# A change to a kernel

A Trainium2 kernel in Tile. Each change is traced through the code before it is run; then its result is given, and at the end why.

## The inputs

From the reference program:

~~~python
D_MODEL = 1024
BATCH = 1
SEQ = 256
DEPTH = 1
DEC_BATCH = 1
DEC_SEQ = 1024
PAST_LEN = 512
GRID_W = 64
D_MIX = D_MODEL
CHUNK = 128
N_DIR = 2
EPS = 1e-6
SSD_INNER = D_MIX // 2
SSD_HEAD_DIM = 64
SSD_HEADS = SSD_INNER // SSD_HEAD_DIM
SSD_GROUPS = 2
SSD_STATE = 128
SSD_CONV = 5
SSD_CONV_DIM = SSD_INNER + 2 * SSD_GROUPS * SSD_STATE
SGU_DIM = D_MIX // 4
SGU_HEADS = 4
SGU_HEAD_DIM = SGU_DIM // SGU_HEADS
S5_DIM = D_MIX // 4
S5_GROUP_CH = 16
S5_GROUPS = S5_DIM // S5_GROUP_CH
S5_STATE = 64
D_FF = 4 * D_MODEL
OFF_Z = 0
OFF_XBC = OFF_Z + SSD_INNER
OFF_DT = OFF_XBC + SSD_CONV_DIM
OFF_SGU = OFF_DT + N_DIR * SSD_HEADS
OFF_S5 = OFF_SGU + 2 * SGU_DIM
IN_DIM = OFF_S5 + S5_DIM
kernel_name = 'hybrid_ssd_sgu_s5_diffusion_step'
_first_inputs = setup_inputs
_narrow_inputs = setup_inputs
~~~

The reference program's inputs, by name, type and shape:

~~~text
x_prompt: float32 [1, 256, 1024]
x_sample: float32 [1, 1024, 1024]
state_ssd: float32 [1, 1, 2, 8, 64, 128]
state_s5_re: float32 [1, 1, 2, 16, 64]
state_s5_im: float32 [1, 1, 2, 16, 64]
c: float32 [1, 1024]
c_ctx: float32 [1024]
ada_w: float32 [1, 1024, 6144]
ada_b: float32 [1, 6144]
norm1_g: float32 [1, 1024]
norm2_g: float32 [1, 1024]
w_in: float32 [1, 1024, 2320]
ssd_conv_w: float32 [1, 5, 1024]
ssd_conv_b: float32 [1, 1024]
ssd_dt_bias: float32 [1, 2, 8]
ssd_a_log: float32 [1, 2, 8]
ssd_d: float32 [1, 8]
ssd_norm_g: float32 [1, 512]
sgu_norm_g: float32 [1, 256]
sgu_w: float32 [1, 4, 128, 128]
sgu_b: float32 [1, 4, 128]
s5_lambda_re: float32 [1, 2, 16, 64]
s5_lambda_im: float32 [1, 2, 16, 64]
s5_log_dt: float32 [1, 2, 16]
s5_b_re: float32 [1, 16, 64, 16]
s5_b_im: float32 [1, 16, 64, 16]
s5_c_re: float32 [1, 16, 16, 64]
s5_c_im: float32 [1, 16, 16, 64]
s5_d: float32 [1, 256]
s5_glu_w: float32 [1, 256, 256]
s5_glu_b: float32 [1, 256]
w_out: float32 [1, 1024, 1024]
ffn_w1: float32 [1, 1024, 4096]
ffn_w2: float32 [1, 4096, 1024]
final_norm_g: float32 [1024]
~~~

## The kernel

This version passes the check below. Parts that the changes do not touch are left out, as marked.

~~~python
import math
from contextlib import ExitStack, contextmanager
import numpy as np
import concourse.bass as bass
import concourse.tile as tile
from concourse import mybir
from concourse._compat import with_exitstack
F32 = mybir.dt.float32
F32R = mybir.dt.float32r
ACT = mybir.ActivationFunctionType
ALU = mybir.AluOpType
PSUM = bass.MemoryType.PSUM
DRAM = bass.MemoryType.DRAM
D = 1024
KD = 8
NCTX = 256
NLAT = 1024
NT = NCTX + NLAT
# ... lines 19 to 22 left out
XW = 1284
JP = 163
# ... lines 25 to 33 left out
def trunk_kernel(ctx: ExitStack, tc: tile.TileContext, I, O):
    nc = tc.nc
    V, S, G, T = nc.vector, nc.scalar, nc.gpsimd, nc.tensor
    def load(dst, src, eng=None):
        (eng or nc.sync).dma_start(out=dst, in_=src)
    def f32(ap):
        return ap.bitcast(F32)
    def tt(out, a, b, op, eng=V):
        eng.tensor_tensor(out=out, in0=a, in1=b, op=op)
    def stt(out, a, sc, b, op0, op1):
        V.scalar_tensor_tensor(out=out, in0=a, scalar=sc, in1=b, op0=op0, op1=op1)
    def act(out, in_, func, **kw):
        S.activation(out=out, in_=in_, func=func, **kw)
# ... lines 47 to 56 left out
    cst = ctx.enter_context(tc.tile_pool(name="cst", bufs=1))
    dram = ctx.enter_context(tc.tile_pool(name="dram", bufs=1, space=DRAM))
    big = ctx.enter_context(tc.tile_pool(name="big", bufs=1))
    wp = ctx.enter_context(tc.tile_pool(name="wp", bufs=2))
# ... lines 61 to 63 left out
    y_d = dram.tile([512, NT], F32, name="y_d")
# ... lines 65 to 73 left out
    pk1 = cst.tile([128, PK1_N], F32, name="pk1")
    load(pk1, I["pk1"])
    pk2 = cst.tile([128, PK2_N], F32, name="pk2")
    def field(name, pk3=None):
        t, tab = (pk1, PK1) if name in PK1 else (pk2, PK2) if name in PK2 else (pk3, PK3)
        o, shape = tab[name]
        n = int(np.prod(shape))
        v = t[:, o:o + n]
        if len(shape) == 2:
            v = v.rearrange("p (a b) -> p a b", a=shape[0])
        return v
    cT, adab, g1 = field("cT"), field("adab"), field("g1")
    g2, gf, ident, tri = field("g2"), field("gf"), field("ident"), field("tri")
    convw, convb, ssdg, sgug = field("convw"), field("convb"), field("ssdg"), field("sgug")
    glub, dtb, alog, dcol = field("glub"), field("dtb"), field("alog"), field("dcol")
    ones = cst.tile([128, 128], F32, name="ones")
    G.memset(ones, 1.0)
    epst = cst.tile([128, 1], F32, name="epst")
    G.memset(epst, EPS)
# ... lines 93 to 98 left out
    nega = cst.tile([128, 16], F32, name="nega")
    ps = ctx.enter_context(tc.tile_pool(name="ps", bufs=1, space=PSUM))
    psw = [None]
    @contextmanager
    def banks(name):
        with tc.tile_pool(name=name, bufs=1, space=PSUM) as psw[0]:
            yield
    psA = ExitStack()
    psA.enter_context(banks("psA"))
    def bank(tag, bufs=1):
        return (psw[0] if tag[0] == "w" else ps).tile([128, 512], F32, tag=tag, name=f"ps_{tag}", bufs=bufs)
    sc = cst.tile([128, 8, 32], F32, name="sc")
    V.memset(sc, 0.0)
    th = cst.tile([128, 8, 2], F32, name="thc")
    act(th, cT, ACT.Tanh, scale=0.5)
    stt(th, th, 1.0, cT, ALU.add, ALU.mult)
    V.tensor_scalar(out=sc[:, :, 0:2], in0=th, scalar1=0.5, scalar2=None, op0=ALU.mult)
    hi = [None] * 3
    lo = [None] * 3
    def big_tiles(t):
        n = TILES[t][1]
        hi[t] = big.tile([128, KD, n], F32R, tag=f"hi{t}", name=f"hi{t}")
        lo[t] = big.tile([128, KD, n], F32R, tag=f"lo{t}", name=f"lo{t}")
    def adaln(q, wtile, W=1024):
        n = W // 4
        J = n // 128
        pa = bank("ad")[:, 0:n]
        for k in range(8):
            w = wtile()
            load(w, I["ada_w"][k * 128:(k + 1) * 128, q * W:(q + 1) * W])
            for i in range(4):
                T.matmul(pa[32 * i:32 * i + 32, :], lhsT=sc[:, k, :],
                         rhs=w[:, i * n:(i + 1) * n], start=(k == 0), stop=(k == 7))
            if k < 7:
                yield
        rw = cst.tile([128, 256], F32, tag="adar", name="adar", bufs=1)[:, 0:n]
        S.copy(rw, pa)
        pt = bank("ad")[:, 0:n]
        for j in range(J):
            T.transpose(pt[:, j * 128:(j + 1) * 128], rw[:, j * 128:(j + 1) * 128], ident)
        cs = slice(q * 4 * J, (q + 1) * 4 * J)
        tt(mod[:, cs, :].rearrange("p (i j) s -> p i j s", i=4),
           pt.rearrange("p (j i z) -> p i j z", j=J, i=4)[:, :, :, 0:2],
           adab[:, cs].rearrange("p (i j) -> p i j", i=4).unsqueeze(3).to_broadcast([128, 4, J, 2]),
           ALU.add)
        yield
# ... lines 145 to 152 stand in the diff
        for j in range(nb):
            for i, q in enumerate(sq):
                T.matmul(p[:, j:j + 1], lhsT=q[:, j * 128:(j + 1) * 128], rhs=ones[:, 0:1],
                         start=(i == 0), stop=(i == len(sq) - 1))
        rstd(p[:, 0:nb], rt, d)
        p = bank(tag, bufs)
# ... lines 159 to 165 stand in the diff
        wh = wp.tile([128, 8, 128], F32R, tag="wh", name="wh", bufs=2)
        wl = wp.tile([128, 8, 128], F32R, tag="wl", name="wl", bufs=2)
        split(wh, wl, raw)
        return wh, wl
    def mm3(out, wh, wl, xh, xl, nk):
        for k in range(nk):
            T.matmul(out, lhsT=wh(k), rhs=xh(k), start=(k == 0), stop=False)
            T.matmul(out, lhsT=wh(k), rhs=xl(k), start=False, stop=False)
            T.matmul(out, lhsT=wl(k), rhs=xh(k), start=False, stop=(k == nk - 1))
    def proj_tile(t, w):
        p = bank("mm", 2)
        n = TILES[t][1]
        mm3(p[:, :n], lambda k: w[0][:, k, :], lambda k: w[1][:, k, :],
            lambda k: hi[t][:, k, :], lambda k: lo[t][:, k, :], KD)
        return p[:, :n]
    evp = ctx.enter_context(tc.tile_pool(name="evp", bufs=1))
    pcv = ctx.enter_context(tc.tile_pool(name="pcv", bufs=1))
    p1 = ctx.enter_context(tc.tile_pool(name="p1", bufs=1))
    def xbt(name, shape, dt=F32):
        return p1.tile(shape, dt, tag="xb", name=name, bufs=2)
    def cvt(name, shape, dt=F32):
        return pcv.tile(shape, dt, tag="cv", name=name, bufs=2)
    def ev(name, dt=F32):
        return evp.tile([128, 512], dt, tag="ev", name=name, bufs=7)
    BLK = [(t, o) for t in range(3) for o in range(0, TILES[t][1], 256)]
# ... lines 191 to 200 stand in the diff
        t, o = BLK[i]
        sq = []
        for j in range(4):
# ... lines 204 to 213 stand in the diff
            x = xb_[i][:, k]
            stt(x, x, gs1[:, k, s:s + 1], r, ALU.mult, ALU.mult)
            act(h, x, ACT.Identity, bias=mod[:, k, s:s + 1])
# ... lines 217 to 223 stand in the diff
            for _ in adaln(q, lambda: stage.pop(0)):
                pass
        stt(gs1, mod[:, 8:16, :], 1.0, g1.unsqueeze(2).to_broadcast([128, 8, 2]), ALU.add, ALU.mult)
    s5h0, s5dd = field("h0"), field("s5dd")
    s5rho = cst.tile([128, 16], F32, name="s5rho")
    s5fin = cst.tile([128, 2, 2, 8], F32, name="s5fin")
    def s5_tables(pool, tmp):
        def tl(name, shape=(128, 16)):
            return tmp.tile(list(shape), F32, name=name)
        R = {}
        c = pool.tile([128, 2, 8, 16], F32, name="s5c")
        bb = pool.tile([128, 2, 2, 8, 16], F32, name="bb")
        pwy = pool.tile([128, 2, 8, 2, 9], F32, name="pwy")
        pwx = pool.tile([128, 2, 8, 2, 8], F32, name="pwx")
        el = pool.tile([128, 2, 16, 17], F32, name="el")
        eh = pool.tile([128, 2, 16, 9], F32, name="eh")
        pk3 = tmp.tile([128, PK3_N], F32, name="pk3")
        load(pk3, I["pk3"])
        lre, lim, st = field("lamre", pk3), field("lamim", pk3), tl("step")
# ... lines 243 to 248 stand in the diff
        mag = tl("mag")
        act(mag, xr_, ACT.Exp)
        k = tl("kk")
        V.tensor_scalar(out=k, in0=xi, scalar1=1.0 / TWO_PI, scalar2=MAGIC, op0=ALU.mult, op1=ALU.add)
        V.tensor_scalar(out=k, in0=k, scalar1=-MAGIC, scalar2=None, op0=ALU.add)
        for cc in (PI_HI, PI_MID, PI_LO):
            stt(xi, k, -cc, xi, ALU.mult, ALU.add)
        PI_F = float(np.nextafter(np.float32(math.pi), np.float32(0)))
        V.tensor_scalar(out=xi, in0=xi, scalar1=-PI_F, scalar2=PI_F, op0=ALU.max, op1=ALU.min)
        xc = tl("xc_")
        V.tensor_scalar(out=xc, in0=xi, scalar1=math.pi / 2, scalar2=None, op0=ALU.is_gt)
        V.tensor_scalar(out=xc, in0=xc, scalar1=-TWO_PI, scalar2=math.pi / 2, op0=ALU.mult, op1=ALU.add)
        tt(xc, xc, xi, ALU.add)
        V.tensor_scalar(out=xc, in0=xc, scalar1=-PI_F, scalar2=PI_F, op0=ALU.max, op1=ALU.min)
        ph = tmp.tile([128, 2, 16], F32, name="ph")
        act(ph[:, 0], xc, ACT.Sin)
        act(ph[:, 1], xi, ACT.Sin)
        lb = tmp.tile([128, 2, 16], F32, name="lb")
        for i in range(2):
            tt(lb[:, i], ph[:, i], mag, ALU.mult)
        t1, t2 = tl("t1_"), tl("t2_")
        tt(t1, lre, lre, ALU.mult)
        tt(t2, lim, lim, ALU.mult)
        tt(t1, t1, t2, ALU.add)
        inv = tl("inv")
        V.reciprocal(out=inv, in_=t1)
        nr = tl("nr")
        V.tensor_scalar(out=nr, in0=lb[:, 0], scalar1=-1.0, scalar2=None, op0=ALU.add)
        cf = tmp.tile([128, 2, 16], F32, name="cf")
        tt(t1, nr, lre, ALU.mult)
        tt(t2, lb[:, 1], lim, ALU.mult)
        tt(t1, t1, t2, ALU.add)
        tt(cf[:, 0], t1, inv, ALU.mult)
        tt(t1, lb[:, 1], lre, ALU.mult)
        tt(t2, nr, lim, ALU.mult)
        tt(t1, t1, t2, ALU.subtract)
        tt(cf[:, 1], t1, inv, ALU.mult)
        ta = tmp.tile([128, 2, 8, 16], F32, name="ta_")
        tb = tmp.tile([128, 2, 8, 16], F32, name="tb_")
        for d in range(2):
            cfr = [cf[:, i, d * 8:(d + 1) * 8].unsqueeze(2).to_broadcast([128, 8, 16]) for i in range(2)]
            cmul(bb[:, 0, d], bb[:, 1, d], cfr[0], cfr[1], b[:, 0], b[:, 1], ta[:, 0], tb[:, 0], V)
        V.tensor_copy(out=c[:, 0], in_=c0[:, 0])
        V.tensor_scalar(out=c[:, 1], in0=c0[:, 1], scalar1=-1.0, scalar2=None, op0=ALU.mult)
        pw = tmp.tile([128, 2, 16, 9], F32, name="pw")
# ... lines 294 to 310 left out
        act(s5rho, xr_, ACT.Exp, scale=8.0)
# ... lines 312 to 316 left out
        for i in range(3):
            dst = el[:, :, :, 1] if i == 2 else u[1 + i]
            cmul(dst[:, 0], dst[:, 1], src[:, 0], src[:, 1], src[:, 0], src[:, 1], g1_, g2_, G)
            src = dst
        for tab, top in ((el, 16), (eh, 8)):
            G.memset(tab[:, 0, :, 0:1], 1.0)
            G.memset(tab[:, 1, :, 0:1], 0.0)
            if tab is eh:
                for i in range(2):
                    G.tensor_copy(out=eh[:, i, :, 1:2], in_=el[:, i, :, 16:17])
            m = 1
            while m < top:
                bc = [tab[:, i, :, m:m + 1].to_broadcast([128, 16, m]) for i in range(2)]
                cmul(tab[:, 0, :, m + 1:2 * m + 1], tab[:, 1, :, m + 1:2 * m + 1],
                     tab[:, 0, :, 1:m + 1], tab[:, 1, :, 1:m + 1], bc[0], bc[1],
                     gp1[:, :, 0:m], gp2[:, :, 0:m], G)
# ... lines 333 to 335 left out
    def s5_prep(pool, R, gp, pk, bds):
        E = G
# ... lines 338 to 349 left out
        for par in range(2):
            for i in range(2):
                S.copy(yz[i * 64:(i + 1) * 64, par, :],
                       Y[par * 64:(par + 1) * 64, i].rearrange("p d k c -> p (d k c)"))
        load(yc_d[gp], yz.rearrange("p a n -> p (a n)"), nc.scalar)
        AB = wp.tile([128, 8, 128], F32, tag="wraw", name="AB", bufs=2).rearrange("p a b -> p (a b)")
# ... lines 356 to 365 left out
        px = bank("w", 5)
        for d in range(2):
            for i in range(2):
                T.transpose(px[:, (d * 2 + i) * 128:(d * 2 + i + 1) * 128],
                            X[:, i, d].rearrange("p k c -> p (k c)"), ident)
        xT_ = pool.tile([128, 512], F32, tag="xT_", name="xT_", bufs=1)
        S.copy(xT_, px)
        load(xt_d[gp], xT_, nc.scalar)
        bd = bds[gp % 2]
        for par in range(2):
            G.tensor_copy(out=bd[par * 64:(par + 1) * 64, :, :, par * 16:(par + 1) * 16],
# ... lines 377 to 391 left out
        cmul(o[0], o[1], L[0], L[1], H[0], H[1], ea, eb, G)
        for i in range(2):
            G.tensor_copy(out=Et[:, i, :, 161:162], in_=dg(eh, i)[:, :, 8:9])
        S.copy(Et[:, :, :, 0:33], Et[:, :, :, 33:66])
        S.copy(Et[:, :, :, 162:196], Et[:, :, :, 33:67])
        load(et_d[gp], Et.rearrange("p a b c -> p (a b c)"), nc.scalar)
    def s5_taps(pool, pk, hf):
        kt = pool.tile([128, 240], F32, tag="kt", name="kt", bufs=1)
        S.copy(kt[:, 112:240], pk[:, 0:128])
        S.copy(kt[:, 0:112], pk[:, 128:240])
        tt(kt[:, 112:128], kt[:, 112:128], pk[:, 240:256], ALU.add)
        for tau in range(8):
            load(kt_d[hf * 8:(hf + 1) * 8, tau].rearrange("g c n -> g c n"), kt[:, (7 - tau) * 16:(7 - tau) * 16 + 128], nc.scalar)
    def s5_prep_all(pool, R):
        bds = [pool.tile([128, 2, 2, 32], F32, name=f"bd{i}") for i in range(2)]
        for z in bds:
            G.memset(z, 0.0)
        for hf in range(2):
            pk = bank("w", 5)
            for a in range(4):
                s5_prep(pool, R, hf * 4 + a, pk, bds)
                if a < 3:
                    yield
            s5_taps(pool, pk, hf)
            yield
    def s5_in_start(m):
        us = cvt("us", [128, 8, JP])
        for pad in (0, 33, 162):
            G.memset(us[:, :, pad:pad + 1], 0.0)
        return us
    def s5_in_tile(t, w, us):
        p = proj_tile(t, w)
        if t == 0:
            S.copy(us[:, :, 1:33], p.rearrange("p (j t) -> p t j", t=8))
        else:
            S.copy(us[:, :, 34:162].rearrange("p t (w j) -> p t w j", j=2)[:, :, :, t - 1],
# ... lines 428 to 431 left out
    def s5_main(pool, gp, s5zm):
# ... lines 433 to 443 left out
        for d in range(2):
# ... lines 445 to 450 left out
            if d == 0:
                e_ = [Et[:, i, 0, 0:JP] for i in range(2)]
            else:
                e_ = [Et[:, i, 1, 33:196][:, ::-1] for i in range(2)]
            eb_ = [z.unsqueeze(1).to_broadcast([128, 2, JP]) for z in e_]
# ... lines 456 to 473 left out
            hb = pool.tile([128, 2, JP], F32, tag="hb", name="hb", bufs=2)
            tt(ha, Gt, eb_[0], ALU.mult, G)
            tt(hb, Gt, eb_[1], ALU.mult, G)
            at = 32 if d == 0 else 1
            for par in range(2):
                rs = slice(par * 64, (par + 1) * 64)
                tt(Ht[0:64, par, :], ha[rs, 0], hb[rs, 1], ALU.subtract, G)
                tt(Ht[64:128, par, :], ha[rs, 1], hb[rs, 0], ALU.add, G)
                for i in range(2):
                    S.copy(s5fin[rs, i, d, gp:gp + 1], Ht[i * 64:(i + 1) * 64, par, at:at + 1])
            Hs.append(Ht)
        yield
        py = bank("w", 5)
        y2 = pool.tile([128, 2, 161], F32, tag="y2", name="y2", bufs=2)
        for par in range(2):
            o = py[:, par * 161:(par + 1) * 161]
# ... lines 490 to 497 left out
    def s5_glu():
        gw = ev("gw").rearrange("p (k m) -> p k m", k=2)
# ... lines 500 to 507 left out
        for m in range(2):
# ... lines 509 to 511 left out
            for t0, tn in ((0, 3), (3, 3), (6, 2)):
                pg = bank("mm", 2)[:, 0:tn * 161]
# ... lines 514 to 516 left out
                sg = ev("sg")[:, 0:tn * 161]
# ... lines 518 to 525 left out
    sguw = ev("sguw").rearrange("p (h q) -> p h q", h=4)
    load(sguw, I["sguwT"], nc.scalar)
    sgub = ev("sgub")[:, 0:256].rearrange("p (a q) -> p a q", a=2)
# ... lines 529 to 536 left out
            raw = wp.tile([128, 8, 128], F32, tag="wraw", name="wraw", bufs=2)
# ... lines 538 to 545 left out
    def vdt(c, wv):
        t = 0 if c < 2 else (1 if c < 6 else 2)
        o = c * 128 - TILES[t][0]
        p = bank("mm", 2)
        mm3(p[:, :272], lambda k: hi[t][:, k, o:o + 128], lambda k: lo[t][:, k, o:o + 128],
            lambda k: wv[k // 4][0][:, k % 4, :], lambda k: wv[k // 4][1][:, k % 4, :], KD)
        if c % 5 == 0:
            va.append(xbt("va", [128, 5, 256]))
        S.copy(va[c // 5][:, c % 5, :], p[:, 0:256])
        V.tensor_copy(out=dtr[:, c, :], in_=p[:, 256:272])
    def sgu_mix():
        for v in va:
            act(v, v, ACT.Gelu_apprx_tanh)
        for c in range(NCH):
            vq = ev("vq")[:, 0:256]
            act(vq, va[c // 5][:, c % 5, :], ACT.Square, accum_out=vss[:, c:c + 1])
        rstd(vss, vr, 256)
        for c in range(NCH):
            v = va[c // 5][:, c % 5, :]
            V.tensor_scalar(out=v, in0=v, scalar1=vr[:, c:c + 1], scalar2=None, op0=ALU.mult)
            pm = bank("mm", 2)
# ... lines 567 to 569 left out
            mx = ev("vq")[:, 0:256].rearrange("p (a b) -> p a b", a=2)
            for a in range(2):
                stt(mx[:, a, :], pm[:, a * 128:(a + 1) * 128], sgug[:, a:a + 1], sgub[:, a, :], ALU.mult, ALU.add)
# ... lines 573 to 577 left out
    def dt_chain():
        def small(name, shape):
            t_ = ev(name)[:, 0:160]
            return t_.rearrange("p (a b) -> p a b", a=shape[1])
        x = small("dtx", [128, NCH, 16])
        tt(x, dtr, dtb.unsqueeze(1).to_broadcast([128, NCH, 16]), ALU.add)
        e = small("dte", [128, NCH, 16])
        act(e, x, ACT.Abs)
        act(e, e, ACT.Exp, scale=-1.0)
        u1 = small("dtu", [128, NCH, 16])
        V.tensor_scalar(out=u1, in0=e, scalar1=1.0, scalar2=None, op0=ALU.add)
        ln = small("dtl", [128, NCH, 16])
        act(ln, u1, ACT.Ln)
        V.tensor_scalar(out=u1, in0=u1, scalar1=-1.0, scalar2=None, op0=ALU.add)
        iz = small("dtz", [128, NCH, 16])
        V.tensor_scalar(out=iz, in0=u1, scalar1=0.0, scalar2=None, op0=ALU.is_equal)
        tt(ln, ln, iz, ALU.add)
        tt(u1, u1, iz, ALU.add)
        V.reciprocal(out=u1, in_=u1)
# ... lines 597 to 602 left out
        for d in range(2):
            tt(dta[:, d, :].rearrange("p (c h) -> p c h", h=8), DTD[:, d, :].rearrange("p (c h) -> p c h", h=8),
               nega[:, d * 8:(d + 1) * 8].unsqueeze(1).to_broadcast([128, NCH, 8]), ALU.mult)
        pc = bank("ad")
# ... lines 607 to 609 left out
        S.copy(col[:, 0], pc[:, 0:80])
        act(col[:, 1], pc[:, 80:160], ACT.Copy, scale=-1.0)
        act(wdec.rearrange("p d c -> p (d c)"), pc[:, 160:320], ACT.Exp)
        tt(wdec[:, 1], wdec[:, 1], DTD[:, 1], ALU.mult)
        act(dtot.rearrange("p d c -> p (d c)"), pc[:, 320:480], ACT.Exp)
        pr = bank("ad")
        for d in range(2):
            T.matmul(pr[0:80, d * 128:(d + 1) * 128], lhsT=dta[:, d, :], rhs=tri[:, d, :], start=True, stop=True)
        rws = ev("rws")[:, 0:256].rearrange("p (d q) -> p d q", d=2)
        S.copy(rws[0:80, :, :].rearrange("p d q -> p (d q)"), pr[0:80, 0:256])
        load(rows_d.rearrange("d c q -> c d q"), rws[0:80, :, :])
    def u_slab(m):
        w = wslab(I["w_in"][:, 1552 + m * 128:1552 + (m + 1) * 128])
        for t, (t0, n) in enumerate(TILES):
            p = proj_tile(t, w)
            us = ev("ue")[:, :n]
            act(us, p, ACT.Gelu_apprx_tanh)
            load(u_d[m * 128:(m + 1) * 128, t0:t0 + n], us, nc.scalar)
    def z_slab(m):
        w = wslab(I["w_in"][:, m * 128:(m + 1) * 128])
        for t, (t0, n) in enumerate(TILES):
            p = proj_tile(t, w)
            zs = ev("ze")[:, :n]
            act(zs, p, ACT.Tanh, scale=0.5)
            stt(zs, zs, 1.0, p, ALU.add, ALU.mult)
            load(z_d[m * 128:(m + 1) * 128, t0:t0 + n], zs)
    def xbc_slab(m):
        w = wslab(I["w_in"][:, 512 + m * 128:512 + (m + 1) * 128])
        xr = cvt("xr", [128, XW + 4])
        G.memset(xr[:, 0:2], 0.0)
        G.memset(xr[:, 258:262], 0.0)
        G.memset(xr[:, 1286:1288], 0.0)
        for t, (t0, n) in enumerate(TILES):
            p = proj_tile(t, w)
            o = 2 + t0 + (4 if t else 0)
            S.copy(xr[:, o:o + n], p)
        acc = xbt("xbc", [128, XW])
        act(acc, xr[:, 0:XW], ACT.Identity, scale=cwh[:, m, 0:1], bias=cbh[:, m:m + 1])
        for j in range(1, 5):
            stt(acc, xr[:, j:j + XW], cwh[:, m, j:j + 1], acc, ALU.mult, ALU.add)
        th = xr[:, 0:XW]
        act(th, acc, ACT.Tanh)
        act(th, th, ACT.Identity, bias=ones[:, 0:1])
        tt(acc, th, acc, ALU.mult, G)
        g, a = (m // 2, m % 2) if m < 4 else (m % 2, m // 2)
        load(xbc_d[g, a], acc)
    def ssd_group(pool, g):
# ... lines 657 to 663 stand in the diff
            return t[:, d, c * 8 + g * 4:c * 8 + g * 4 + 4]
        def tok_major(xc):
            pt = bank("wa", 2)
            for a in range(3):
                T.transpose(pt[:, a * 128:(a + 1) * 128], xc[:, a], ident)
            bt = pool.tile([128, 128], F32, tag="bt", name="bt", bufs=2)
            S.copy(bt, pt[:, 256:384])
            return pt[:, 0:256].rearrange("p (h e) -> p h e", h=4), bt, pt[:, 384:512]
        def new_state(tag, bufs, d, c, px, bt, h, name):
            xw = pool.tile([128, 4, 64], F32, tag="xw", name="xw", bufs=2)
            tt(xw, px, scal(wdec, d, c).unsqueeze(2).to_broadcast([128, 4, 64]), ALU.mult, V if d else G)
            pst = bank("ws")[:, 0:256]
            T.matmul(pst, lhsT=bt, rhs=xw.rearrange("p h e -> p (h e)"), start=True, stop=True)
            hn = pool.tile([128, 256], F32, tag=tag, name=name, bufs=bufs)
            if h is None:
                S.copy(hn, pst)
            else:
                v4 = lambda z: z.rearrange("p (h e) -> p h e", h=4)
                tt(v4(hn), v4(h), scal(dtot, d, c).unsqueeze(2).to_broadcast([128, 4, 64]), ALU.mult, G)
                tt(hn, hn, pst, ALU.add)
            return hn
        def init(d, tag, bufs):
            h = pool.tile([128, 256], F32, tag=tag, name="h0", bufs=bufs)
            load(h, I["ssd0"][:, d * 512 + g * 256:d * 512 + (g + 1) * 256])
            return h
        def right():
            px, bt, _ = tok_major(chunk_xbc(1, 3))
# ... lines 691 to 697 stand in the diff
            for c in range(9, 2, -1):
                px, bt, _ = tok_major(chunk_xbc(c, 3))
                hb[c - 1] = new_state(f"hb{g}", 9, 1, c, px, bt, hb[c], "hb")
                yield
        def outputs():
            hf = None
            for c in range(NCH):
                if c == 2:
                    load(O["ssdo"][:, g * 256:(g + 1) * 256], hf)
                    hf = init(0, "hf", 2)
                xc = chunk_xbc(c, 4)
# ... lines 709 to 715 stand in the diff
                for hh in range(4):
                    act(rb[:, 1, hh], rb[:, 1, hh], ACT.Identity, bias=cbk[:, hh:hh + 1])
                    stt(rb[:, 1, hh], rb[:, 0, hh], cf[:, hh:hh + 1], rb[:, 1, hh], ALU.subtract, ALU.min)
                act(rb[:, 1], rb[:, 1], ACT.Exp)
                px, bt, pcb = tok_major(xc)
                T.matmul(pcb, lhsT=xc[:, 2], rhs=xc[:, 3], start=True, stop=True)
                cm = pool.tile([128, 2, 128], F32, tag="cm", name="cm", bufs=2)
                tt(cm, pcb.unsqueeze(1).to_broadcast([128, 2, 128]), tri[:, 0:2], ALU.mult)
                for d, E in ((0, V), (1, G)):
                    tt(rb[:, d], rb[:, 1], cm[:, d].unsqueeze(1).to_broadcast([128, 4, 128]), ALU.mult, E)
                xd = pool.tile([128, 2, 4, 64], F32, tag="xd", name="xd", bufs=2)
                tt(xd, px.unsqueeze(1).to_broadcast([128, 2, 4, 64]),
                   DTD[:, :, c * 8 + g * 4:c * 8 + g * 4 + 4].unsqueeze(3).to_broadcast([128, 2, 4, 64]), ALU.mult)
                py = bank("wb", 2)[:, 0:256].rearrange("p (a q) -> p a q", a=2)
                for a in range(2):
                    T.matmul(py[:, a, :], lhsT=diagd[:, 2 * g + a, :], rhs=xc[:, a], start=True, stop=False)
                    for d in range(2):
                        for par in range(2):
                            T.matmul(py[par * 64:(par + 1) * 64, a, :], lhsT=xd[:, d, 2 * a + par],
                                     rhs=rb[:, d, 2 * a + par], start=False, stop=(d == 1))
                hs_ = (hf, hb[c])
                dirs = [d for d in range(2) if hs_[d] is not None]
                po = bank("wb", 2).rearrange("p (d a q) -> p d a q", d=2, a=2)
                for d in dirs:
                    for a in range(2):
# ... lines 741 to 751 stand in the diff
        return right(), outputs()
    gate1, sh2, gate2 = mod[:, 16:24, :], mod[:, 24:32, :], mod[:, 40:48, :]
    def mixed_tile(t):
        t0, n = TILES[t]
        big_tiles(t)
        sq = ev("sq")[:, :n]
        yg = []
        for k in range(4):
            y, z = ev("y")[:, :n], ev("z")[:, :n]
            load(y, y_d[k * 128:(k + 1) * 128, t0:t0 + n])
            load(z, z_d[k * 128:(k + 1) * 128, t0:t0 + n])
            stt(y, z, 0.5, y, ALU.mult, ALU.mult)
            act(z if k else sq, y, ACT.Square)
            if k:
                tt(sq, sq, z, ALU.add, G)
            yg.append(y)
        for k in range(2):
            u, mx = ev("u")[:, :n], ev("mx")[:, :n]
            load(u, u_d[k * 128:(k + 1) * 128, t0:t0 + n])
            load(mx, mix_d[k * 128:(k + 1) * 128, t0:t0 + n])
            tt(u, u, mx, ALU.mult)
            split(hi[t][:, 4 + k, :], lo[t][:, 4 + k, :], u)
        for k in range(2):
            m5 = ev("m5")[:, :n]
            load(m5, m5_d[k * 128:(k + 1) * 128, t0:t0 + n])
# ... lines 777 to 783 stand in the diff
    def acc_tile(m):
        a = (cvt if m < 2 else xbt if m < 4 else p2t)("acc", [128, NT])
        load(a, I["xT"][m * 128:(m + 1) * 128, :], nc.sync)
        return a
    def out_slab(m, tiles):
        w = wslab(I["w_out"][:, m * 128:(m + 1) * 128])
        for t in tiles:
            p = proj_tile(t, w)
            t0, n = TILES[t]
            a = acc[m][:, t0:t0 + n]
            s = STREAM[t]
            stt(a, p, gate1[:, m, s:s + 1], a, ALU.mult, ALU.add)
    with tc.tile_pool(name="pv", bufs=1) as pv, tc.tile_pool(name="p5", bufs=1) as p5, ExitStack() as stk:
        px = stk.enter_context(tc.tile_pool(name="px", bufs=1))
        x_block(0, px)
        with tc.tile_pool(name="p5t", bufs=1) as p5t:
            R5 = s5_tables(p5, p5t)
        p5w = stk.enter_context(tc.tile_pool(name="p5w", bufs=1))
        r = x_stats(0)
        wv = [v_weights(pv, 0)]
        ada_norm1()
        wv.append(v_weights(pv, 1))
        x_norm(0, r)
        x_block(1, px)
        x_block(2, px)
        w5 = [wslab(I["w_in"][:, 2064 + m * 128:2192 + m * 128], nc.scalar) for m in range(2)]
        us = [s5_in_start(m) for m in range(2)]
        x_block(3, px)
# ... lines 812 to 821 stand in the diff
            if i % 2 == 0:
                for m in range(2):
                    s5_in_tile(i // 2, w5[m], us[m])
        for m in range(2):
            s5_in_store(m, us[m])
# ... lines 827 to 834 stand in the diff
        V.memset(s5zm, 1.0)
        for pad in (0, 33, 162):
            V.memset(s5zm[:, :, pad:pad + 1], 0.0)
        prev = None
        for gp in range(8):
            cur = s5_main(p5m, gp, s5zm)
            next(cur)
            if prev:
                next(prev, None)
            prev = cur
        next(prev, None)
    load(O["s5o"].rearrange("r p d g -> p r d g"), s5fin)
    for m in (0, 1, 4, 6):
        xbc_slab(m)
    dt_chain()
    for m in range(2):
        u_slab(m)
    psA.close()
    with tc.tile_pool(name="pd", bufs=1) as pd, banks("psB"):
        diagd = pd.tile([128, 4, 128], F32, name="diagd")
        for i in range(4):
            G.tensor_scalar(out=diagd[:, i], in0=ident, scalar1=dcol[:, i:i + 1], scalar2=None, op0=ALU.mult)
        (right0, out0), (right1, out1) = [ssd_group(pd, g) for g in range(2)]
        ada = (x for q in range(4, 12) for x in adaln(q, lambda: pd.tile([128, 512], F32, tag="aw", name="aw", bufs=2), 512))
        def step(n):
            for _ in range(n):
                next(ada, None)
        def drain(g):
            for _ in g:
                pass
        drain(right0)
# ... lines 866 to 888 stand in the diff
            out_slab(m, (0, 1))
    p2 = ctx.enter_context(tc.tile_pool(name="p2", bufs=1))
    ctx.enter_context(banks("psC"))
    def p2t(name, shape):
# ... lines 893 to 907 stand in the diff
        big_tiles(t)
        for k in range(KD):
            tm = ev("tm")[:, :n]
            stt(tm, acc[k][:, t0:t0 + n], gs2[:, k, s:s + 1], r, ALU.mult, ALU.mult)
            act(hi[t][:, k, :], tm, ACT.Identity, bias=sh2[:, k, s:s + 1])
            stt(lo[t][:, k, :], tm, sh2[:, k, s:s + 1], f32(hi[t][:, k, :]), ALU.add, ALU.subtract)
    acc += [acc_tile(m) for m in range(4, KD)]
    mixed_tile(2)
    for m in range(4, 8):
        out_slab(m, (0, 1))
    for t in (0, 1):
        norm2_apply(t, norm2_stats(t))
    for m in range(8):
        out_slab(m, (2,))
    def ffn1_start(i):
        w = wslab(I["w1"][:, i * 128:(i + 1) * 128])
        hh = p2.tile([128, NT], F32R, tag="hh", name="hh", bufs=2)
        hl = p2.tile([128, NT], F32R, tag="hl", name="hl", bufs=2)
        return w, hh, hl
    def ffn1(h, tiles):
        w, hh, hl = h
        for t in tiles:
            t0, n = TILES[t]
            p = proj_tile(t, w)
            r = ev("rl")[:, :n]
            act(r, p, ACT.Relu)
            act(r, r, ACT.Square)
            split(hh[:, t0:t0 + n], hl[:, t0:t0 + n], r)
    def w2_rows(i):
        raw = wp.tile([128, 8, 128], F32, tag="wraw", name="wraw", bufs=2).rearrange("p a b -> p (a b)")
        load(raw, I["w2"][i * 128:(i + 1) * 128, :])
        wh = p2.tile([128, D], F32R, tag="w2h", name="w2h", bufs=2)
        wl = p2.tile([128, D], F32R, tag="w2l", name="w2l", bufs=2)
        split(wh, wl, raw)
        return wh, wl
    def ffn2(hw, m, t0, n):
        p = bank("w", 5)[:, :n]
        sl = slice(m * 128, (m + 1) * 128)
        for j, (h, w) in enumerate(hw):
            xh, xl = h[1][:, t0:t0 + n], h[2][:, t0:t0 + n]
            T.matmul(p, lhsT=w[0][:, sl], rhs=xh, start=(j == 0), stop=False)
            T.matmul(p, lhsT=w[0][:, sl], rhs=xl, start=False, stop=False)
            T.matmul(p, lhsT=w[1][:, sl], rhs=xh, start=False, stop=(j == len(hw) - 1))
        a = acc[m][:, t0:t0 + n]
        s = int(t0 >= NCTX)
        stt(a, p, gate2[:, m, s:s + 1], a, ALU.mult, ALU.add)
    def final_norm(t0):
        tags = [("hi0", "lo0"), ("hi1", "hi1"), ("lo1", "lo1"), ("hi2", "hi2"), ("lo2", "lo2")][t0 // 256]
        last = t0 == NT - 256
        if t0:
            z = big.tile([128, 2, KD, 256], F32, tag=tags[0], name="fin")
            sq, o = z[:, 0], z[:, 1]
        else:
            sq, o = [big.tile([128, KD, 256], F32, tag=g_, name="fin") for g_ in tags]
        for k in range(KD):
            act(sq[:, k], acc[k][:, t0:t0 + 256], ACT.Square)
            if last and k:
                tt(sq[:, 0], sq[:, 0], sq[:, k], ALU.add)
# ... lines 966 to 972 stand in the diff
                act(o[:, k], x, ACT.Copy, scale=gk)
                tt(o[:, k], o[:, k], r, ALU.mult, G)
            else:
                stt(o[:, k], x, gk, r, ALU.mult, ALU.mult)
            if k % 2:
                load(O["yT"][(k - 1) * 128:(k + 1) * 128, t0:t0 + 256].rearrange("(a p) n -> p a n", p=128), o[:, k - 1:k + 1])
    NF = DFF // 128
    hs = [ffn1_start(i) for i in range(2)]
    r = norm2_stats(2)
    ffn1(hs[0], (0, 1))
    norm2_apply(2, r)
    ffn1(hs[1], (0, 1))
    for h in hs:
        ffn1(h, (2,))
    for i in range(NF - 2):
        w = w2_rows(i)
        for m in range(8):
            for t0, n in TILES:
                ffn2([(hs[0], w)], m, t0, n)
        hs = [hs[1], ffn1_start(i + 2)]
        ffn1(hs[1], (0, 1, 2))
    hw = [(hs[j], w2_rows(NF - 2 + j)) for j in range(2)]
    for t0 in range(0, NT, 256):
        for m in range(8):
            ffn2(hw, m, t0, 256)
        if t0:
            final_norm(t0 - 256)
    final_norm(NT - 256)
_OUT = {"yT": (D, NT), "ssdo": (128, 1024), "s5o": (2, 128, 2, 8)}
def _pack(fields):
    tab, o = {}, 0
    for n, shape in fields:
# ... lines 1005 to 1014 stand in the diff
    def col(v, n):
        return v.reshape(n, 128).T
    def sg(v):
        return v.reshape(2, 8, 2, 64).transpose(2, 3, 0, 1).reshape(128, 16)
    def sb(v):
        return v.reshape(8, 2, 64, 16).transpose(1, 2, 0, 3).reshape(128, 8, 16)
    k, q = np.arange(128)[:, None], np.arange(128)[None, :]
    tri = np.stack([k <= q, k >= q, k > q, k < q], axis=1).astype(np.float32)
    def rows(v):
        return np.broadcast_to(v.reshape(1, -1), (128, v.size))
    P = dict(
        cT=np.stack([f["c_ctx"], f["c"][0]], axis=-1).reshape(8, 128, 2).transpose(1, 0, 2),
        adab=col(f["ada_b"][0], 48), g1=col(f["norm1_g"][0], 8), g2=col(f["norm2_g"][0], 8),
        gf=col(f["final_norm_g"], 8),
        convw=f["ssd_conv_w"][0].T.reshape(8, 128, 5).transpose(1, 0, 2), convb=col(f["ssd_conv_b"][0], 8),
        dtb=rows(f["ssd_dt_bias"][0]), alog=rows(f["ssd_a_log"][0]),
        dcol=np.repeat(f["ssd_d"][0].reshape(4, 2).T, 64, axis=0), ssdg=col(f["ssd_norm_g"][0], 4),
        sgug=col(f["sgu_norm_g"][0], 2), glub=col(f["s5_glu_b"][0], 2),
        lamre=sg(f["s5_lambda_re"][0]), lamim=sg(f["s5_lambda_im"][0]),
        logdt=np.repeat(f["s5_log_dt"][0].reshape(2, 8, 2).transpose(2, 0, 1).reshape(2, 16), 64, axis=0),
        h0=np.stack([sg(f["state_s5_re"][0, 0]), sg(f["state_s5_im"][0, 0])], axis=1),
        b5=np.stack([sb(f["s5_b_re"][0]), sb(f["s5_b_im"][0])], axis=1),
        c5=np.stack([sb(f["s5_c_re"][0].transpose(0, 2, 1)), sb(f["s5_c_im"][0].transpose(0, 2, 1))], axis=1),
        s5dd=np.tile(f["s5_d"][0].reshape(16, 16).T, (8, 1)),
        ident=np.eye(128, dtype=np.float32), tri=tri,
    )
    def pack(tab):
        return np.concatenate([np.ascontiguousarray(P[n]).reshape(128, -1) for n in tab], axis=1)
    A = dict(
        xT=np.concatenate([f["x_prompt"][0], f["x_sample"][0]], axis=0).T,
        pk1=pack(PK1), pk2=pack(PK2), pk3=pack(PK3),
        ada_w=f["ada_w"][0], w_in=f["w_in"][0], w_out=f["w_out"][0], w1=f["ffn_w1"][0], w2=f["ffn_w2"][0],
        sguwT=f["sgu_w"][0].transpose(2, 0, 1), sgub=f["sgu_b"][0], gluw=f["s5_glu_w"][0],
        ssd0=f["state_ssd"][0, 0].transpose(3, 0, 1, 2).reshape(128, 1024),
    )
    return {n: np.ascontiguousarray(v) for n, v in A.items()}
def unlayout(r):
    yT = np.asarray(r["yT"]).T
    ssd = np.asarray(r["ssdo"]).reshape(128, 2, 8, 64).transpose(1, 2, 3, 0)
    s5 = np.asarray(r["s5o"]).reshape(2, 2, 64, 2, 8).transpose(0, 3, 4, 1, 2).reshape(2, 2, 16, 64)
    return (np.ascontiguousarray(yT[None, :NCTX]), np.ascontiguousarray(yT[None, NCTX:]),
            np.ascontiguousarray(ssd[None, None]), np.ascontiguousarray(s5[0][None, None]),
            np.ascontiguousarray(s5[1][None, None]))
def kernel(**inputs):
    import concourse.bacc as _bacc
# ... lines 1060 to 1063 left out
    I = {n: nc.dram_tensor(n, a.shape, mybir.dt.from_np(a.dtype), kind="ExternalInput").ap() for n, a in arrays.items()}
# ... lines 1065 to 1069 left out
~~~

## The check

Each version is built for the chip and then run in the instruction-level simulator with its race detector on. The run must end, and the outputs must be finite and agree with the reference within bounds. A version can fail by a data race, a semaphore race, a deadlock, NaN or inf, wrong values, a read of memory that it has not written, or a refusal by the build. The simulator fills memory that was never written with NaN and refuses most reads of bytes that still belong to an earlier tile. Tile gives a tile its slot at its first write; tiles of one tag take their slots in the order in which the code first writes them, while other ready work may be reordered; a deadlock over slots is found when the kernel is built.

## Change 1, to the kernel above

~~~diff
--- before.py
+++ after.py
@@ -145,8 +145,7 @@
     def rstd(pss_ap, r_ap, n):
         act(r_ap, pss_ap, ACT.Sqrt, scale=1.0 / n, bias=epst)
         V.reciprocal(out=r_ap, in_=r_ap)
-    def rows_rstd(sq, r, d, tag="ad", bufs=1):
-        n = r.shape[-1]
+    def rows_rstd(sq, n, d, tag="ad", bufs=1):
         nb = n // 128
         rt = cst.tile([128, 4], F32, tag="rt", name="rt", bufs=3)[:, 0:nb]
         p = bank(tag, bufs)
@@ -159,7 +158,7 @@
         for j in range(nb):
             T.matmul(p[:, j * 128:(j + 1) * 128], lhsT=rt[:, j:j + 1].to_broadcast([128, 128]), rhs=ident,
                      start=True, stop=True)
-        S.copy(r, p[:, 0:n])
+        return p[:, 0:n]
     def wslab(src, eng=None):
         raw = wp.tile([128, 8, 128], F32, tag="wraw", name="wraw", bufs=2)
         load(raw, src.rearrange("(k p) m -> p k m", p=128), eng)
@@ -191,10 +190,11 @@
     xb_ = []
     def x_block(i, px):
         t, o = BLK[i]
-        if o == 0:
-            big_tiles(t)
+        if i == 2:
+            x = big.tile([128, KD, 256], F32, tag="hi2", name="x2")
+        else:
+            x = px.tile([128, KD, 256], F32, tag="x", name="x", bufs=2)
         c0 = TILES[t][0] + o
-        x = px.tile([128, KD, 256], F32, tag="x", name="x", bufs=2)
         load(x, I["xT"].rearrange("(k p) n -> p k n", p=128)[:, :, c0:c0 + 256])
         xb_.append(x)
     def x_stats(i):
@@ -204,10 +204,12 @@
             sq.append(ev("sq").rearrange("p (a n) -> p a n", a=2))
             act(sq[j], xb_[i][:, 2 * j:2 * j + 2], ACT.Square)
         r = ev("r")[:, 0:256]
-        rows_rstd([q[:, a] for q in sq for a in range(2)], r, D)
+        S.copy(r, rows_rstd([q[:, a] for q in sq for a in range(2)], 256, D))
         return r
     def x_norm(i, r):
         t, o = BLK[i]
+        if o == 0:
+            big_tiles(t)
         s = STREAM[t]
         for k in range(KD):
             h, l = hi[t][:, k, o:o + 256], lo[t][:, k, o:o + 256]
@@ -217,7 +219,7 @@
             stt(l, x, mod[:, k, s:s + 1], f32(h), ALU.add, ALU.subtract)
     def ada_norm1():
         stage = []
-        for tag in ("hi1", "lo1", "hi2", "lo2"):
+        for tag in ("hi2", "lo2", "hi1", "lo1"):
             st_ = big.tile([128, 4, 1024], F32, tag=tag, name="adaw")
             stage += [st_[:, i, :] for i in range(4)]
         for q in (1, 0):
@@ -243,6 +245,8 @@
         b = field("b5", pk3).rearrange("p r (g c) -> p r g c", g=8)
         c0 = field("c5", pk3).rearrange("p r (g c) -> p r g c", g=8)
         act(st, field("logdt", pk3), ACT.Exp)
+        act(nega, alog, ACT.Exp)
+        V.tensor_scalar(out=nega, in0=nega, scalar1=-1.0, scalar2=None, op0=ALU.mult)
         xr_, xi = tl("xr_"), tl("xi_")
         tt(xr_, lre, st, ALU.mult)
         tt(xi, lim, st, ALU.mult)
@@ -657,7 +661,7 @@
         hb = {1: None}
         def chunk_xbc(c, n):
             o = xoff(c)
-            xc = pool.tile([128, n, 128], F32, tag=f"xc{n}", name="xc", bufs=2)
+            xc = pool.tile([128, 4, 128], F32, tag="xc", name="xc", bufs=3)[:, 0:n]
             load(xc, xbc_d[g, 0:n, :, o:o + 128].rearrange("a p n -> p a n"))
             return xc
         def scal(t, d, c):
@@ -691,7 +695,7 @@
             hb[0] = new_state(f"hb{g}", 9, 1, 1, px, bt, None, "hb")
             yield
             px, bt, _ = tok_major(chunk_xbc(0, 3))
-            hbf = new_state("hbf", 1, 1, 0, px, bt, hb[0], "hbf")
+            hbf = new_state("hf", 2, 1, 0, px, bt, hb[0], "hbf")
             load(O["ssdo"][:, 512 + g * 256:512 + (g + 1) * 256], hbf)
             hb[9] = init(1, f"hb{g}", 9)
             yield
@@ -709,7 +713,7 @@
                 rb = pool.tile([128, 2, 4, 128], F32, tag="rb", name="rb", bufs=3)
                 load(rb, rows_d[:, c * 8 + g * 4:c * 8 + g * 4 + 4, :].partition_broadcast(128))
                 cf, cbk = scal(col, 0, c), scal(col, 1, c)
-                er = pool.tile([128, 2, 2, 128], F32, tag="er", name="er", bufs=2)
+                er = pool.tile([128, 2, 2, 128], F32, tag="er", name="er", bufs=3)
                 for par in range(2):
                     rs = slice(par * 64, (par + 1) * 64)
                     act(er[rs], rb[rs].rearrange("p d (a e) q -> p d a e q", e=2)[:, :, :, par], ACT.Exp)
@@ -741,11 +745,10 @@
                         T.matmul(po[:, d, a], lhsT=hs_[d][:, a * 128:(a + 1) * 128], rhs=xc[:, 3], start=True, stop=True)
                 ds = slice(dirs[0], dirs[-1] + 1)
                 tt(er[:, ds], po[:, ds], er[:, ds], ALU.mult)
-                e_ = er[:, dirs[0]]
-                tt(e_, e_, py, ALU.add)
+                tt(cm, er[:, dirs[0]], py, ALU.add)
                 if len(dirs) == 2:
-                    tt(e_, e_, er[:, 1], ALU.add, G)
-                load(y_d[g * 256:(g + 1) * 256].rearrange("(a p) n -> p a n", p=128)[:, :, c * 128:(c + 1) * 128], e_)
+                    tt(cm, cm, er[:, 1], ALU.add, G)
+                load(y_d[g * 256:(g + 1) * 256].rearrange("(a p) n -> p a n", p=128)[:, :, c * 128:(c + 1) * 128], cm)
                 if c < NCH - 1:
                     hf = new_state("hf", 2, 0, c, xd[:, 0], bt, hf, "hf")
                 yield
@@ -777,7 +780,7 @@
             act(hi[t][:, 6 + k, :], m5, ACT.Copy, scale=0.5)
             stt(lo[t][:, 6 + k, :], m5, 0.5, f32(hi[t][:, 6 + k, :]), ALU.mult, ALU.subtract)
         r = ev("r")[:, :n]
-        rows_rstd([sq], r, 512, *(("mm", 2) if t < 2 else ("ad", 1)))
+        S.copy(r, rows_rstd([sq], n, 512, *(("mm", 2) if t < 2 else ("ad", 1))))
         for k in range(4):
             stt(yg[k], yg[k], ssdg[:, k:k + 1], r, ALU.mult, ALU.mult)
             split(hi[t][:, k, :], lo[t][:, k, :], yg[k])
@@ -812,10 +815,12 @@
         x_block(4, px)
         load(pk2, I["pk2"])
         prep = s5_prep_all(p5w, R5)
+        rs = {i: x_stats(i) for i in (1, 2)}
         for i in range(1, 5):
-            x_norm(i, x_stats(i))
+            x_norm(i, rs[i])
             next(prep)
-            next(prep)
+            if i < 3:
+                rs[i + 2] = x_stats(i + 2)
         for i in range(5):
             for c in (2 * i, 2 * i + 1):
                 vdt(c, wv)
@@ -827,8 +832,8 @@
         V.tensor_scalar(out=cwh, in0=convw, scalar1=0.5, scalar2=None, op0=ALU.mult)
         V.tensor_scalar(out=cbh, in0=convb, scalar1=0.5, scalar2=None, op0=ALU.mult)
         V.tensor_scalar(out=glubh, in0=glub, scalar1=0.5, scalar2=None, op0=ALU.mult)
-        act(nega, alog, ACT.Exp)
-        V.tensor_scalar(out=nega, in0=nega, scalar1=-1.0, scalar2=None, op0=ALU.mult)
+        for _ in prep:
+            pass
         sgu_mix()
     with tc.tile_pool(name="p5m", bufs=1) as p5m:
         s5zm = p5m.tile([128, 2, JP], F32, name="s5zm")
@@ -866,23 +871,22 @@
         for m in (2, 3, 5, 7):
             xbc_slab(m)
         for c, _ in enumerate(out0):
-            step(6)
+            step(3)
             if c >= 5:
                 next(right1, None)
                 next(right1, None)
-        step(4)
         drain(right1)
         z_slab(0)
         z_slab(1)
         s5_glu()
-        acc = []
-        ow = iter(())
         for c, _ in enumerate(out1):
             if c == 0:
                 z_slab(2)
                 z_slab(3)
+            step(4)
             if c in (2, 6):
                 mixed_tile(c // 4)
+        step(64)
         stt(gs2, mod[:, 32:40, :], 1.0, g2.unsqueeze(2).to_broadcast([128, 8, 2]), ALU.add, ALU.mult)
         acc = [acc_tile(m) for m in range(4)]
         for m in range(4):
@@ -893,15 +897,15 @@
         return p2.tile(shape, F32, tag="acc", name=name, bufs=4)
     def norm2_stats(t):
         t0, n = TILES[t]
-        tot = ev("sq")[:, :n]
-        act(tot, acc[0][:, t0:t0 + n], ACT.Square)
-        for k in range(1, KD):
-            sq = ev("sq")[:, :n]
+        ring = [z[:, i, :n] for z in (p2.tile([128, 2, 512], F32, tag="w2l", name="sqa", bufs=2),
+                                      p2.tile([128, 2, 512], F32, tag="w2l", name="sqb", bufs=2)) for i in (0, 1)]
+        tot = ring[0]
+        for k in range(KD):
+            sq = ring[1 + k % 3] if k else tot
             act(sq, acc[k][:, t0:t0 + n], ACT.Square)
-            tt(tot, tot, sq, ALU.add, G)
-        r = ev("r")[:, :n]
-        rows_rstd([tot], r, D)
-        return r
+            if k:
+                tt(tot, tot, sq, ALU.add, G)
+        return rows_rstd([tot], n, D)
     def norm2_apply(t, r):
         t0, n = TILES[t]
         s = STREAM[t]
@@ -966,7 +970,7 @@
             elif k % 2:
                 tt(sq[:, k - 1], sq[:, k - 1], sq[:, k], ALU.add, G)
         r = ev("r")[:, 0:256]
-        rows_rstd([sq[:, k] for k in ((0,) if last else range(0, KD, 2))], r, D)
+        S.copy(r, rows_rstd([sq[:, k] for k in ((0,) if last else range(0, KD, 2))], 256, D))
         for k in range(KD):
             x, gk = acc[k][:, t0:t0 + 256], gf[:, k:k + 1]
             if k in (2, 5, 7):
@@ -1005,10 +1009,10 @@
         tab[n] = (o, shape)
         o += int(np.prod(shape))
     return tab, o
-PK1, PK1_N = _pack([("cT", (8, 2)), ("adab", (48,)), ("g1", (8,)), ("h0", (2, 16)), ("ident", (128,))])
+PK1, PK1_N = _pack([("cT", (8, 2)), ("adab", (48,)), ("g1", (8,)), ("h0", (2, 16)), ("alog", (16,)), ("ident", (128,))])
 PK3, PK3_N = _pack([("lamre", (16,)), ("lamim", (16,)), ("logdt", (16,)), ("b5", (2, 128)), ("c5", (2, 128))])
 PK2, PK2_N = _pack([("g2", (8,)), ("gf", (8,)), ("tri", (4, 128)), ("convw", (8, 5)), ("convb", (8,)),
-                    ("ssdg", (4,)), ("sgug", (2,)), ("glub", (2,)), ("dtb", (16,)), ("alog", (16,)),
+                    ("ssdg", (4,)), ("sgug", (2,)), ("glub", (2,)), ("dtb", (16,)),
                     ("dcol", (4,)), ("s5dd", (16,))])
 def layout(inp):
     f = {k: np.asarray(v) for k, v in inp.items()}
~~~

### Trace

1. The hunks in order.
 - `rows_rstd` takes `n` and returns `p[:, 0:n]` in PSUM; there is no final copy.
 - `x_block` drops `big_tiles`; block 2 goes into `big` tag `hi2`, the others into `px` tag `x`.
 - `x_stats` copies out itself; `x_norm` calls `big_tiles` at `o == 0`.
 - `ada_norm1` stages through hi2, lo2, hi1, lo1.
 - `nega` is computed in `s5_tables`.
 - `xc3`/`xc4` become one `xc` tag with 3 slots; `hbf` moves to tag `hf`; `er` gets 3 slots; the output sum goes into `cm`.
 - `mixed_tile` and `final_norm` copy `r` out.
 - The main code reorders stats, the `prep` generator and the `step` counts; `acc = []` and `ow` go.
 - `norm2_stats` squares into tag `w2l` and returns PSUM.
 - `alog` moves from PK2 to PK1.

2. `rows_rstd` callers. x_stats: `S.copy(r, rows_rstd([...], 256, D))`; mixed: `rows_rstd([sq], n, 512, *...)`; final: 256, D. All match the new signature, and all three copy at once. `norm2_stats` returns the bank itself: `return rows_rstd([tot], n, D)`. For n=512 four matmuls of 128 columns fill 512 fp32, one bank. Each is start and stop, so nothing accumulates; a later start clears bits, not data, as the Trainium skill's PSUM page states.

3. Is the PSUM `r` legal in norm2_apply? `stt(tm, acc[k]..., gs2[:, k, s:s + 1], r, ...)` runs on Vector with in0 in SBUF and in1 in PSUM. The PSUM page allows one PSUM tensor input to a VectorE instruction, so the operand is legal. The output `tm` is SBUF.

4. Could tag `ad` (one slot) lock up while `r` is held? For t=0: first `p` is read by rstd, second `p` takes the slot, norm2_apply(0) reads it, then norm2_stats(1) asks for the bank. For t=2, `ffn1(hs[0], (0, 1))` lies between; it uses `bank("mm", 2)` only. All ada steps are over by then (step 12). No requester of `ad` sits before the last reader of `r`, so there is no cycle.

5. The ring in norm2_stats. Two tiles [128,2,512] F32 = 4096 bytes each, the same as `w2l` [128,D] at 4 bytes, with bufs=2 in both. Indices: k=0 writes ring[0]; k=1 ring[2]; k=2 ring[3]; k=3 ring[1]; k=7 ring[2]. `tot` is never overwritten by a square. First writes are sqa at k=0 and sqb at k=1, in order. Each call's tiles end at the tot matmul and the last add, so the next call and later `w2_rows` get the slots. For n=256 the slices are `z[:, i, :256]`, all written before being read. The G adds touch SBUF only.

6. Block 2 in `hi2`. It needs 8*256*4 = 8 KiB in a 16 KiB slot. First writes on this one-slot tag: adaw (ada_norm1), x2 (x_block(2), after ada_norm1), hi[2] (x_norm(3), whose BLK is (2,0)). adaw's last reader is in ada_norm1. x2's readers are x_stats(2) and x_norm(2), both traced before x_norm(3). Does x_norm(2) need hi[2]? BLK[2] = (1,256), so it writes hi[1], set by x_norm(1). No cycle.

7. `px` tag `x`, 2 slots: x0, x1, x3, x4. x3 takes x0's slot after x_norm(0), which is already traced. x4 takes x1's after x_norm(1), traced later than x_block(4). Does x_norm(1) depend on x4? It needs x1, rs[1], mod, and hi1/lo1, whose adaw tiles were consumed. Does anything ahead of it need the sync load of x4? x1's load precedes, and the scheduler may let ready work pass. x_stats(4) comes after x_norm(2). It closes.

8. hi[] readers before assignment? `big_tiles(0)` is in x_norm(0), `big_tiles(1)` in x_norm(1), `big_tiles(2)` in x_norm(3). The first `proj_tile`/`vdt` calls come after the loop over 1..4. Before them, wslab, v_weights and us padding run in the printed lines, and none of these reads hi[]. Stage order: q=1 pops the eight slices of hi2, lo2; q=0 those of hi1, lo1; 16 in all.

9. `ev` (7 slots) with two r's outstanding. `sguw` and `sgub` are loaded early and live to sgu_mix: 2. x_stats(2): r1 plus four sq = 5, total 7. r2's first write is the S.copy, after the matmuls that free the sq tiles. x_stats(3) follows x_norm(1): r2, four sq, 2 held = 7. x_stats(4) follows x_norm(2): r3, four sq, 2 = 7. It fits exactly. Lines 529 to 536 are left out; a further holder there would make an sq wait for r1's release by x_norm(1), which needs no later sq, so that is still not a cycle. Index check: i=1 makes rs[3], i=2 makes rs[4]; rs[1..4] all exist when read.

10. `prep` has 4 yields per hf, 8 in all. Four nexts finish hf=0 including `s5_taps`; `for _ in prep` does hf=1 before sgu_mix, inside the `with` that holds p5 and p5w, with psA current for `bank("w", 5)`. s5_main, the reader of xt_d, yc_d, et_d and kt_d, starts after it. `stk` is not closed in the printed lines between.

11. `nega`: `alog` is in PK1, so `field("alog")` slices pk1, loaded at the top; `pack(PK1)` iterates the same table, so offsets agree. `nega` is a cst tile declared earlier; its reader dt_chain is much later. PK1 grows 64 bytes and PK2 shrinks 64.

12. Steps: q=4..11, 8 yields each, 64. out0 gives 30, out1 gives 40, then step(64); all are done before the gs2 line and the first out_slab, the first readers of mod[:,16:48]. In between, `pa` holds `ad` across yields. Who else asks for `ad`? mixed_tile(0) and (1) pass `("mm", 2)`; z_slab goes through `mm`; s5_glu's printed bank is `mm`; ssd uses wa, wb, ws. A middle trip: after step 30 (q=7, six of eight) no `ad` request comes before the next step. `pd` is still open for `aw`.

13. SSD tags. `xc`: each tile dies within its chunk, so three slots suffice for in-order first writes. `hf`: drain(right0) writes hbf and stores it; out0 keeps one hf across a yield. At c=5 right1's second next writes hbf in the other slot, freed when the previous state was consumed; the DMA releases it for c=6. At c=2 the old hf and the init make two. No trip needs three. Space: xc −1024, er +2048, hbf −1024 bytes: zero.

14. `cm` as sum. Earlier readers are the two products into `rb[:, d]` on V and G; py's matmuls read rb, so the write of cm follows both, and Tile tracks it. Shapes are [128,2,128] for cm, `er[:, dirs[0]]` and py; py is the sole PSUM input. At c=0 dirs=[1] gives er[:,1]+py; at c=1 dirs=[0]; otherwise G adds er[:,1], all in SBUF. The store reads cm. Same sums as before.

15. Removed names: `ow` has no remaining use in the printed loop; `acc` is assigned before out_slab runs.

16. Every suspicion closes. The riskiest new access is the x2 tile inside `hi2` between adaw and hi[2], closed by x_norm(2) preceding `big_tiles(2)` in x_norm(3). The exact fit of `ev` is the next one. The forecast is a pass.

Verdict before the run: it passes the check (chance of passing: 88 in 100).

### Result

The version passed the check.

## Why change 1 passed

A near version deadlocked:

~~~text
DeadlockException: Deadlock detected!
Tile sq_6398 (needed by I-6402, InstActivation from kernel.py::46) is waiting for a slot of tag 'w2l' of pool 'p2' (bufs=2); all of that tag's slots are held by sq_6395, sq_6397.
Tile wraw_7265 (needed by I-7266, InstDMACopy from kernel.py::38) is waiting for a slot of tag 'wraw' (without tag= or offset=, a tile's tag is its name) of pool 'wp' (bufs=2); all of that tag's slots are held by wraw_7041, wraw_7167.
Tile wh_7169 (needed by I-7171, InstActivation from kernel.py::46) is waiting for a slot of tag 'wh' (without tag= or offset=, a tile's tag is its name) of pool 'wp' (bufs=2); all of that tag's slots are held by wh_6781, wh_6789.
[cut]
~~~

From that version to this one:

~~~diff
--- before.py
+++ after.py
@@ -880,6 +880,4 @@
         z_slab(1)
         s5_glu()
-        acc = []
-        ow = iter(())
         for c, _ in enumerate(out1):
             if c == 0:
@@ -900,6 +898,6 @@
     def norm2_stats(t):
         t0, n = TILES[t]
-        ring = [p2.tile([128, 2, 512], F32, tag="w2l", name="sq", bufs=2)[:, i, :n] for i in (0, 1)]
-        ring += [p2.tile([128, 2, 512], F32, tag="w2l", name="sq", bufs=2)[:, i, :n] for i in (0, 1)]
+        ring = [z[:, i, :n] for z in (p2.tile([128, 2, 512], F32, tag="w2l", name="sqa", bufs=2),
+                                      p2.tile([128, 2, 512], F32, tag="w2l", name="sqb", bufs=2)) for i in (0, 1)]
         tot = ring[0]
         for k in range(KD):
~~~

The weakest place is the ring in `norm2_stats`: four halves over a tag with two slots. The line that keeps it right is `ring = [z[:, i, :n] for z in (...) for i in (0, 1)]`. Its tuple is evaluated once, so two tiles, `sqa` and `sqb`, each give both halves. `tot` and `ring[1]` lie in `sqa`, and `ring[2]` and `ring[3]` in `sqb`. First writes are `sqa` at k=0 and `sqb` at k=1; after that no slot is requested.

The near version put the `tile()` call inside each comprehension over `i`, so it made four tiles and used one half of each. At k=0 the first tile (`tot`) takes a slot, at k=1 `ring[2]` takes the other, and at k=2 `ring[3]` needs a third. The message says this: `sq_6398` waits for `w2l` (bufs=2), held by `sq_6395` and `sq_6397`. That these are `ring[3]`, `ring[0]` and `ring[2]` is likely from the numbers: four `tile()` calls in a row would be 6395 to 6398, and the one missing from the message, 6396, would be `ring[1]`, first written at k=3. `tot` lives to the final matmul, and `ring[2]` is used again at k=4 and k=7, where its last add waits, through `tot`, for the add that k=2 must feed. The `wraw` and `wh` waits are likely consequences. Deciding rule, from the settled facts and the message: a slot is taken at first write and kept until the tile's last access. The deleted `acc` and `ow` lines were dead.

On a chip. No chip run of this version is shown, and a pass in the simulator leaves that open.

The trace in hindsight. Step 5 decided it: it counts "Two tiles [128,2,512]" with bufs=2, finds first writes `sqa` at k=0 and `sqb` at k=1, and sees that `tot` is never overwritten. That is the line on which the near version died, though step 16 ranks the `hi2` reuse as riskiest. Recounted: 7 `ev` slots at each of the three later stats calls, 64 ada yields against 30 + 40 steps before the final drain, and a net SSD space change of zero. Step 9 rested partly on left-out lines and said so; the pass settles that doubt, along with the `x` and `hi2` slot orders, for the build and simulator only.

To carry over. When scratch tiles are carved out of a small tag, count how many `tile()` calls run, not how many slices result, and check that those alive at once, from first write to last use, do not exceed `bufs`, or else that the last use which frees a slot needs neither the waiting tile nor anything held behind it.
